# Semaphore credits and first-trip waits in the load, gate and heads blocks

A Trainium2 kernel in raw Bass, reviewed for correctness before it was run.

## The reference

~~~python
import jax, jax.numpy as jnp
from jax import lax
import numpy as np
D_MODEL = 2048
BATCH = 1
SEQ = 1024
DEPTH = 1
CHUNK = 64
LEFT_CHUNKS = 8
N_BAND = LEFT_CHUNKS + 1
HEAD_DIM = 128
D_MIX = D_MODEL
D_A = D_MIX // 2
D_B = D_MIX - D_A
H_A = D_A // HEAD_DIM
H_B = D_B // HEAD_DIM
REL_CLIP = 128
H_IDX = 8
D_IDX = 64
TOPK_MAX = 256
Q_BLOCK = 128
D_PLE = 256
ROPE_THETA = 10000.0
LN_EPS = 1e-5
NEG = -1e30
ALPHA = (2.0 * DEPTH) ** 0.25
BETA = (8.0 * DEPTH) ** -0.25
SPLIT_SIZES = (D_A, D_A, D_A, D_A, D_B, HEAD_DIM, HEAD_DIM, D_B, H_IDX * D_IDX, D_IDX, H_IDX)
V_PARTS = (2, 6)
D_IN = sum(SPLIT_SIZES)
SPLIT_IDX = tuple(int(v) for v in np.cumsum(SPLIT_SIZES)[:-1])
kernel_name = 'hybrid_chunk_relpos_dsa_deepnorm'
def layer_norm(x, g, b):
    xf = x.astype(jnp.float32)
    mu = jnp.mean(xf, -1, keepdims=True)
    var = jnp.mean(jnp.square(xf - mu), -1, keepdims=True)
    y = (xf - mu) * lax.rsqrt(var + LN_EPS)
    return (y * g.astype(jnp.float32) + b.astype(jnp.float32)).astype(x.dtype)
def rope_tables(positions, dim):
    inv = ROPE_THETA ** (-jnp.arange(0, dim, 2, dtype=jnp.float32) / dim)
    ang = positions.astype(jnp.float32)[..., None] * inv
    ang = jnp.concatenate([ang, ang], -1)[:, :, None, :]
    return jnp.cos(ang), jnp.sin(ang)
def apply_rope(t, cos, sin):
    t1, t2 = jnp.split(t, 2, axis=-1)
    rot = jnp.concatenate([-t2, t1], -1)
    return (t.astype(jnp.float32) * cos + rot.astype(jnp.float32) * sin).astype(t.dtype)
def chunk_relpos_attention(q, k, v, rel_bias):
    Bn, S, H, Dh = q.shape
    nc = S // CHUNK
    qc = q.reshape(Bn, nc, CHUNK, H, Dh)
    def band(t):
        t = t.reshape(Bn, nc, CHUNK, H, Dh)
        tp = jnp.pad(t, ((0, 0), (LEFT_CHUNKS, 0), (0, 0), (0, 0), (0, 0)))
        return jnp.concatenate([tp[:, j:j + nc] for j in range(N_BAND)], axis=2)
    kb, vb = band(k), band(v)
    s = jnp.einsum('bnqhd,bnkhd->bnhqk', qc, kb).astype(jnp.float32) * (Dh ** -0.5)
    qi = jnp.arange(CHUNK)[:, None]
    slot = jnp.arange(N_BAND * CHUNK)[None, :]
    dist = LEFT_CHUNKS * CHUNK + qi - slot
    bias = rel_bias[:, jnp.clip(dist, -REL_CLIP, REL_CLIP) + REL_CLIP]
    key_chunk = jnp.arange(nc)[:, None] - LEFT_CHUNKS + slot // CHUNK
    s = s + bias.astype(jnp.float32)[None, None]
    s = jnp.where((key_chunk >= 0)[None, :, None, None, :], s, NEG)
    pr = jax.nn.softmax(s, axis=-1).astype(v.dtype)
    o = jnp.einsum('bnhqk,bnkhd->bnqhd', pr, vb)
    return o.reshape(Bn, S, H * Dh)
def indexed_sparse_attention(q, k, v, q_idx, k_idx, w_idx, topk):
    Bn, S = q.shape[:2]
    nb = S // Q_BLOCK
    key_pos = jnp.arange(S)
    def blockify(t):
        return jnp.moveaxis(t.reshape((Bn, nb, Q_BLOCK) + t.shape[2:]), 1, 0)
    def one_block(args):
        blk, qb, qib, wib = args
        t = blk * Q_BLOCK + jnp.arange(Q_BLOCK)
        visible_end = (t // CHUNK + 1) * CHUNK
        admissible = key_pos[None, :] < visible_end[:, None]
        dots = jnp.einsum('bqhd,bsd->bqhs', qib, k_idx).astype(jnp.float32) * (D_IDX ** -0.5)
        score = jnp.einsum('bqh,bqhs->bqs', wib.astype(jnp.float32) * (H_IDX ** -0.5), jax.nn.relu(dots))
        score = jnp.where(admissible[None], score, NEG)
        top_val, top_idx = lax.top_k(score, topk)
        sel_valid = top_val > 0.5 * NEG
        k_sel = jax.vmap(lambda kk, ii: kk[ii])(k, top_idx)
        v_sel = jax.vmap(lambda vv, ii: vv[ii])(v, top_idx)
        s = jnp.einsum('bqhd,bqkd->bhqk', qb, k_sel).astype(jnp.float32) * (HEAD_DIM ** -0.5)
        s = jnp.where(sel_valid[:, None], s, NEG)
        pr = jax.nn.softmax(s, axis=-1).astype(v.dtype)
        return jnp.einsum('bhqk,bqkd->bqhd', pr, v_sel)
    out = lax.map(one_block, (jnp.arange(nb), blockify(q), blockify(q_idx), blockify(w_idx)))
    return jnp.moveaxis(out, 0, 1).reshape(Bn, S, H_B * HEAD_DIM)
def hybrid_layer(x, p_i, rope_h, rope_i, w_in, b_in, rel_bias, w_out, w_ple, w_pg, b_pg, ln_g, ln_b, topk):
    Bn, S, _ = x.shape
    cos_h, sin_h = rope_h
    cos_i, sin_i = rope_i
    proj = x @ w_in + b_in
    qa, ka, va, ga, qb, kb, vb, gb, qi, ki, wi = jnp.split(proj, SPLIT_IDX, axis=-1)
    ya = chunk_relpos_attention(qa.reshape(Bn, S, H_A, HEAD_DIM), ka.reshape(Bn, S, H_A, HEAD_DIM),
                                va.reshape(Bn, S, H_A, HEAD_DIM), rel_bias)
    qb = apply_rope(qb.reshape(Bn, S, H_B, HEAD_DIM), cos_h, sin_h)
    kb = apply_rope(kb.reshape(Bn, S, 1, HEAD_DIM), cos_h, sin_h).reshape(Bn, S, HEAD_DIM)
    qi = apply_rope(qi.reshape(Bn, S, H_IDX, D_IDX), cos_i, sin_i)
    ki = apply_rope(ki.reshape(Bn, S, 1, D_IDX), cos_i, sin_i).reshape(Bn, S, D_IDX)
    yb = indexed_sparse_attention(qb, kb, vb, qi, ki, wi, topk)
    y = jnp.concatenate([ya * jax.nn.silu(ga), yb * jax.nn.silu(gb)], axis=-1) @ w_out
    ple = jax.nn.sigmoid(x @ w_pg + b_pg) * (p_i @ w_ple)
    return layer_norm(ALPHA * x + y + ple, ln_g, ln_b)
def setup_inputs(seed: int = 0) -> dict:
    key = jax.random.key(seed)
    ks = jax.random.split(key, 14)
    f32 = jnp.float32
    x = jax.random.normal(ks[0], (BATCH, SEQ, D_MODEL), f32)
    p = jax.random.normal(ks[1], (DEPTH, BATCH, SEQ, D_PLE), f32)
    start = jax.random.randint(ks[2], (BATCH, 1), 0, 4096, dtype=jnp.int32)
    positions = start + jnp.arange(SEQ, dtype=jnp.int32)[None, :]
    col_scale = jnp.concatenate([jnp.full((n,), BETA if i in V_PARTS else 1.0, f32)
                                 for i, n in enumerate(SPLIT_SIZES)])
    w_in = jax.random.normal(ks[3], (DEPTH, D_MODEL, D_IN), f32) * (D_MODEL ** -0.5) * col_scale
    b_in = 0.01 * jax.random.normal(ks[4], (DEPTH, D_IN), f32)
    rel_bias = 0.2 * jax.random.normal(ks[5], (DEPTH, H_A, 2 * REL_CLIP + 1), f32)
    w_out = jax.random.normal(ks[6], (DEPTH, D_MIX, D_MODEL), f32) * (D_MIX ** -0.5) * BETA
    w_ple = jax.random.normal(ks[7], (DEPTH, D_PLE, D_MODEL), f32) * (D_PLE ** -0.5) * BETA
    w_ple_gate = jax.random.normal(ks[8], (DEPTH, D_MODEL, D_MODEL), f32) * (D_MODEL ** -0.5)
    b_ple_gate = 0.01 * jax.random.normal(ks[9], (DEPTH, D_MODEL), f32)
    ln_g = 1.0 + 0.02 * jax.random.normal(ks[10], (DEPTH, D_MODEL), f32)
    ln_b = 0.01 * jax.random.normal(ks[11], (DEPTH, D_MODEL), f32)
    return {'x': x, 'p': p, 'positions': positions, 'w_in': w_in, 'b_in': b_in, 'rel_bias': rel_bias,
            'w_out': w_out, 'w_ple': w_ple, 'w_ple_gate': w_ple_gate, 'b_ple_gate': b_ple_gate,
            'ln_g': ln_g, 'ln_b': ln_b}
def reference(x, p, positions, w_in, b_in, rel_bias, w_out, w_ple, w_ple_gate, b_ple_gate, ln_g, ln_b):
    S = x.shape[1]
    topk = min(TOPK_MAX, S // 4)
    rope_h = rope_tables(positions, HEAD_DIM)
    rope_i = rope_tables(positions, D_IDX)
    for i in range(DEPTH):
        x = hybrid_layer(x, p[i], rope_h, rope_i, w_in[i], b_in[i], rel_bias[i], w_out[i], w_ple[i],
                         w_ple_gate[i], b_ple_gate[i], ln_g[i], ln_b[i], topk)
    return x
_drawn_inputs = setup_inputs
def setup_inputs(seed=0):
    import zlib
    import numpy as np
    out = dict(_drawn_inputs(seed))
    spreads = {}
    factors = {'b_in': 8.0,
     'rel_bias': 8.0,
     'w_out': 3.039,
     'b_ple_gate': 54.87,
     'ln_g': 8.197,
     'ln_b': 16.649}
    for name, (base, spread) in spreads.items():
        noise = np.random.default_rng([zlib.crc32(name.encode()), seed]).standard_normal(out[name].shape)
        drawn = base * np.exp(spread * noise) if base else spread * noise
        out[name] = __import__('jax').numpy.asarray(drawn.astype(out[name].dtype))
    for name, factor in factors.items():
        out[name] = (out[name] * factor).astype(out[name].dtype)
    return out
~~~

## The kernel before

This version passed the check below.

Parts that the change does not touch are left out, as marked.

~~~python
from contextlib import ExitStack
import numpy as np
import concourse.bass as bass
from concourse import mybir
F32 = mybir.dt.float32
F32R = mybir.dt.float32r
BF16 = mybir.dt.bfloat16
I32 = mybir.dt.int32
ALU = mybir.AluOpType
ACT = mybir.ActivationFunctionType
P = 128
SEQ = 1024
D_MODEL = 2048
D_IN = 6984
D_PLE = 256
CHUNK = 64
HEAD_DIM = 128
H_A = 8
H_B = 8
H_IDX = 8
D_IDX = 64
TOPK = 256
REL_CLIP = 128
N_REL = 2 * REL_CLIP + 1
ROPE_THETA = 10000.0
LN_EPS = 1e-5
ALPHA = 2.0 ** 0.25
NEG = -1e30
TAKEN = -3e38
KT = D_MODEL // P
ST = SEQ // P
HALF = SEQ // 2
COL = 512
BIAS_COLS = D_IN // P
COL_QA, COL_KA, COL_VA, COL_GA, COL_QB, COL_KB, COL_VB, COL_GB, COL_QI = 0, 8, 16, 24, 32, 40, 41, 42, 50
COL_KW = BIAS_COLS * P
KW = D_IDX + H_IDX
FIRST_PICKED = TOPK // P
BAND_TILES = 5
MASK_AT = [P, 0] + [2 * P + sum((j + 1) * P for j in range(FIRST_PICKED, b)) for b in range(FIRST_PICKED, ST)]
MASK_COLS = MASK_AT[-1] + SEQ
SCORE_AT = [None, None] + [m - 2 * P for m in MASK_AT[2:]]
SCORE_COLS = MASK_COLS - 2 * P
# ... lines 44 to 46 left out
ROUND = 1.5 * 2 ** 23
PI_BELOW = 3.1415925
# ... lines 49 to 51 left out
class Store:
    def __init__(self, nc, ctx):
        self.nc, self.ctx = nc, ctx
    def sb(self, name, shape, dt=F32):
        return self.ctx.enter_context(self.nc.sbuf_tensor(name, shape, dt))
    def ps(self, name, shape):
        return self.ctx.enter_context(self.nc.psum_tensor(name, shape, F32))
class Chain:
    def __init__(self, eng, sem):
        self.eng, self.sem, self.n, self.base = eng, sem, 0, 0
    def step(self, ins):
        ins.then_inc(self.sem, 1)
        self.n += 1
    def wait(self):
        hold(self.eng, self.sem, self.base + self.n)
    def link(self, ins):
        self.step(ins)
        self.wait()
    def enter(self, i, per):
        self.start, self.per, self.base, self.n = self.base + self.n, per, self.base + self.n + i * per, 0
# ... lines 72 to 80 left out
def load_block(nc, sem, m, io):
    with ExitStack() as ctx:
# ... lines 83 to 97 left out
        small_in, b_turned, b_ok = sem("small_in"), sem("b_turned"), sem("b_ok")
        x_turned, x_hi_ok, x_free = sem("x_turned"), sem("x_hi_ok"), sem("x_free")
        tab_steps, rest_ok, tab_ok, head_tab_out = sem("tab_steps"), sem("rest_ok"), sem("tab_ok"), sem("head_tab_out")
        rel_in, rel_ok, rel_out = sem("rel_in"), sem("rel_ok"), sem("rel_out")
        x_rows = io["x"].rearrange("(t p) d -> t p d", p=P)
        tables = [(0, m.sin_i, 0.0), (0, m.cos_i, 0.25), (1, head_tab[:, 0, :], 0.0), (1, head_tab[:, 1, :], 0.25)]
        with nc.Block() as block:
            @block.sync
            def _(sp):
                with sp.Fori(0, ST // 2) as i:
                    for j in range(2):
                        sp.wait_ge(x_free, 4 * (i * 2 + j))
                        sp.dma_start(x_row[:, j, :], x_rows[bass.ds(i * 2 + j, 1), :, :].rearrange("t p d -> p (t d)")) \
                            .then_inc(x_in[j], 16)
                sp.wait_ge(rel_ok, 1)
                sp.dma_start(io["rel_pad"][:, 0:3 * P - 1], rel[:, 0:3 * P - 1]).then_inc(rel_out, 16)
                sp.wait_ge(rel_out, 16)
                pad = io["rel_pad"]
                sp.dma_start(io["rel_skew"], bass.AP(tensor=pad.tensor, offset=pad.offset + P - 1,
                                                     ap=[[3 * P, H_A], [-1, P], [1, 2 * P]])).then_inc(rel_out, 16)
                sp.wait_ge(rel_out, 32)
            @block.gpsimd
            def _(pool):
                nc.gpsimd.memset(m.ident, 0.0).then_inc(ident_zero, 1)
                pool.wait_ge(ident_zero, 1)
                nc.gpsimd.affine_select(out=m.ident, in_=m.ident, compare_op=ALU.not_equal, fill=1.0, base=0,
                                        pattern=[[-1, P]], channel_multiplier=1).then_inc(ident_ok, 1)
            @block.tensor
            def _(pe):
                pe.wait_ge(ident_ok, 1)
                with pe.Fori(0, ST // 2) as i:
                    for j in range(2):
                        pe.wait_ge(x_in[j], 16 * (i + 1))
                        for g in range(4):
                            pe.wait_ge(x_free, 4 * (i * 2 + j) + g + 1)
# ... lines 133 to 158 left out
            def _(dve):
# ... lines 160 to 168 left out
                dve.wait_ge(rel_in, 16)
                nc.vector.tensor_copy(rel[:, 0:P - 1], rel[:, P - 1:P].to_broadcast([H_A, P - 1])).then_inc(rel_ok, 1)
                ch = Chain(dve, tab_steps)
                dve.wait_ge(small_in, 64)
# ... lines 173 to 193 left out
def index_block(nc, sem, m, io):
    with ExitStack() as ctx:
        st = Store(nc, ctx)
        RAW, PART = 2, 4
# ... lines 198 to 216 left out
        TILES = 5
# ... lines 218 to 220 left out
        PER_TILE = len(steps) // 4
        with nc.Block() as block:
            @block.sync
            def _(sp):
                for t, (c0, n) in enumerate(cols):
                    for c in range(4):
                        k = 4 * t + c
                        if k >= RAW:
                            sp.wait_ge(lo_ok, k - RAW + 1)
                        sp.dma_start(w_raw[:, k % RAW, :, 0:n], w_rows[c, :, :, c0:c0 + n]).then_inc(raw_in[k % RAW], 16)
                    if t == 1:
# ... lines 232 to 245 left out
            @block.gpsimd
            def _(pool):
                for k in range(4 * TILES):
                    n = cols[k // 4][1]
                    pool.wait_ge(hi_ok, k + 1)
                    nc.gpsimd.tensor_tensor(w_lo[:, k % PART, :, 0:n], w_raw[:, k % RAW, :, 0:n],
                                            f(w_hi[:, k % PART, :, 0:n]), ALU.subtract).then_inc(lo_ok, 1)
            @block.scalar
            def _(act):
# ... lines 255 to 339 left out
            def _(pe):
                def project(t):
# ... lines 342 to 344 left out
                    for c in range(4):
                        k = 4 * t + c
                        pe.wait_ge(lo_ok, k + 1)
                        for kk in range(4):
                            for h in range(2):
# ... lines 350 to 382 left out
def gate_block(nc, sem, m, io):
    with ExitStack() as ctx:
        st = Store(nc, ctx)
        SLOTS = 3
# ... lines 387 to 396 left out
        NP, NG = D_PLE // P, KT
        CH = NP + NG
        BLOCKS = D_MODEL // COL
        ROUNDS = TOPK // 8 // BLOCKS
        PICKED = ST - FIRST_PICKED
# ... lines 402 to 405 left out
        ple_done, ple_ok, gate_done, biased, sigmoid_ok, bank_free = (
            sem("ple_done"), sem("ple_ok"), sem("gate_done"), sem("g_biased"), sem("sigmoid_ok"), sem("g_bank_free"))
        term_out, pick_steps = sem("term_out"), sem("pick_steps")
        out_cols = io["gate_term"].rearrange("(t p) n -> p t n", p=P)
        with nc.Block() as block:
            @block.sync
            def _(sp):
                sp.dma_start(p_row, io["p"].rearrange("(t p) d -> p t d", p=P)).then_inc(p_in, 16)
                with sp.Fori(0, BLOCKS) as i:
                    for c in range(CH):
                        sp.wait_ge(lo_ok, i * CH + c)
                        rows = io["w_ple"][c * P:(c + 1) * P] if c < NP else io["w_pg"][(c - NP) * P:(c - NP + 1) * P]
                        sp.dma_start(w_raw[:, c % SLOTS, :], rows[:, bass.ds(i * COL, COL)]).then_inc(raw_in[c % SLOTS], 16)
                        if c == SLOTS:
                            sp.wait_ge(bank_free, (i + 1) * ST)
                            sp.dma_start(bias[:], io["b_pg"][bass.ds(i * COL, COL)].partition_broadcast(P)).then_inc(bias_in, 16)
            @block.gpsimd
            def _(pool):
                pool.sem_inc(lo_ok, SLOTS - 1)
                with pool.Fori(0, BLOCKS) as i:
                    for c in range(CH):
                        pool.wait_ge(hi_ok, i * CH + c + 1)
                        nc.gpsimd.tensor_tensor(w_lo[:, c % SLOTS, :], w_raw[:, c % SLOTS, :], f(w_hi[:, c % SLOTS, :]),
                                                ALU.subtract).then_inc(lo_ok, 1)
            @block.tensor
            def _(pe):
                pe.wait_ge(p_in, 16)
                for s in range(ST):
                    for k in range(NP):
                        last = nc.tensor.transpose(bank[s][:, bass.ts(k, P)], p_row[:, s, bass.ts(k, P)], m.ident)
                    last.then_inc(p_turned, 1)
                pe.wait_ge(p_lo_ok, ST)
                with pe.Fori(0, BLOCKS) as i:
                    for c in range(CH):
                        pe.wait_ge(lo_ok, i * CH + c + SLOTS)
                        for s in range(ST):
                            at = bass.ts(s, P)
                            if c == 0:
                                pe.wait_ge(bank_free, i * ST + s + 1)
                            if c == NP:
                                pe.wait_ge(ple_ok, i * ST + s + 1)
                            if c < NP:
                                last = matmul3(nc, bank[s][:], pt_hi[:, c, at], pt_lo[:, c, at], w_hi[:, c % SLOTS, :],
                                               w_lo[:, c % SLOTS, :], c == 0, c == NP - 1)
# ... lines 450 to 461 left out
            def _(act):
                def split_hi(i, c):
                    c, i = c % CH, i + c // CH
                    act.wait_ge(raw_in[c % SLOTS], 16 * (i * (CH // SLOTS) + c // SLOTS + 1))
                    old = c - SLOTS
                    if old % CH == NP - 1:
                        act.wait_ge(ple_done, (i + old // CH + 1) * ST)
                    elif old % CH == CH - 1:
                        if not (isinstance(i, int) and i == 0):
                            act.wait_ge(gate_done, i * ST)
                    elif old >= 0 or not (isinstance(i, int) and i == 0):
                        before = (i + old // CH) * len(counted) + counted.index(old % CH) + 1
                        act.wait_ge(chunk_used, before)
                    nc.scalar.copy(w_hi[:, c % SLOTS, :], w_raw[:, c % SLOTS, :]).then_inc(hi_ok, 1)
                def column_block(i, last):
                    for c in range(CH):
                        if c + 2 < CH or not last:
                            split_hi(i, c + 2)
                        if c == NP - 1:
                            act.wait_ge(term_out, 16 * i)
                            for s in range(ST):
                                act.wait_ge(ple_done, i * ST + s + 1)
                                nc.scalar.copy(term[:, s, :], bank[s][:]).then_inc(ple_ok, 1)
                    for s in range(ST):
                        act.wait_ge(biased, i * ST + s + 1)
                        nc.scalar.activation(bank[s][:], bank[s][:], ACT.Sigmoid).then_inc(sigmoid_ok, 1)
                    act.wait_ge(bank_free, (i + 2) * ST)
                    act.dma_start(out_cols[:, :, bass.ds(i * COL, COL)], term[:]).then_inc(term_out, 16)
                for s in range(ST):
                    act.wait_ge(p_turned, s + 1)
# ... lines 492 to 498 left out
                column_block(BLOCKS - 1, True)
                act.wait_ge(term_out, 16 * BLOCKS)
            @block.vector
            def _(dve):
# ... lines 503 to 509 left out
                def rounds(first, n):
                    group = [FIRST_PICKED + (first + j) % PICKED for j in range(n)]
                    for b in group:
                        at = m.scores[:, SCORE_AT[b]:SCORE_AT[b] + (b + 1) * P]
                        ch.step(nc.vector.max(best[:, b, :], at))
                    ch.wait()
                    for b in group:
                        at = m.scores[:, SCORE_AT[b]:SCORE_AT[b] + (b + 1) * P]
                        ch.step(nc.vector.match_replace(out=at, in_to_replace=best[:, b, :], in_values=at, imm_value=TAKEN))
                    ch.wait()
                EACH = PICKED * ROUNDS // KT
                with dve.Fori(0, BLOCKS) as i:
# ... lines 522 to 550 left out
QK_AT = [2, 4, 6, 9, 13, 17, 21, 25]
EXP_AT = [3, 5, 7, 10, 14, 18, 22, 26]
NORM_AT = [3, 5, 7, 10, 15, 19, 23, 27]
TURN_AT = [4, 6, 9, 13, 17, 21, 25, 29]
PV_AT = [6, 8, 11, 15, 20, 24, 28, 31]
ATTEND = 32
def block_rounds(b):
    return 1 + (b >= 4), b + max(0, b - 4)
HEAD_ROUNDS = sum(block_rounds(b)[0] for b in range(ST))
V_ROUNDS = 2
def heads_block(nc, sem, m, io):
    with ExitStack() as ctx:
        st = Store(nc, ctx)
        SLOTS, LEAD, KC = 4, 3, 2
        PER = KT // KC
# ... lines 566 to 592 left out
        SCALE = HEAD_DIM ** -0.5
        A_TURN, B_TURN = 4 * PER, 2 * PER
# ... lines 595 to 609 left out
        def all_turns(eng, run):
# ... lines 611 to 617 left out
            run(turn_b(H_B - 1, last=True), False)
        def wait(eng, s, value):
            if not (isinstance(value, int) and value <= 0):
                eng.wait_ge(s, value)
        def blocks_before(t, b):
            return t.head * ST + b
        def width(t, b):
# ... lines 625 to 635 left out
        with nc.Block() as block:
            @block.sync
            def _(sp):
                sp.dma_start(tab[:], io["head_tab"].rearrange("c p s -> p c s")).then_inc(tab_in, 16)
                def run(t, more):
                    for c in range(PER * len(t.tiles)):
                        role, tile, _ = t.tiles[c // PER]
                        wait(sp, lo_ok, t.chunk0 + (c - SLOTS + 1))
                        sp.dma_start(w_raw[:, c % SLOTS, :, :], w_rows[c % PER, :, :, bass.ds(tile * P, P)]) \
                            .then_inc(raw_in[c % SLOTS], 16)
                        if c == 4 and t.group == "A" and not ropes(t, "q"):
                            h = 0 if t.head is None else t.head + 1
                            wait(sp, band_ok, h)
                            sp.dma_start(toeplitz, io["rel_skew"][bass.ds(h, 1), :, :].rearrange("h p n -> p (h n)")) \
                                .then_inc(toep_in, 16)
                all_turns(sp, run)
            @block.gpsimd
            def _(pool):
                def run(t, more):
                    for c in range(PER * len(t.tiles)):
                        pool.wait_ge(hi_ok, t.chunk0 + (c + 1))
                        nc.gpsimd.tensor_tensor(w_lo[:, c % SLOTS, :, :], w_raw[:, c % SLOTS, :, :],
                                                f(w_hi[:, c % SLOTS, :, :]), ALU.subtract).then_inc(lo_ok, 1)
                        if c == 2 * PER and t.group == "A" and not ropes(t, "q"):
                            h = 0 if t.head is None else t.head + 1
                            if t.head is not None:
                                pool.wait_ge(low_ok, blocks_before(t, ST))
                            hold(pool, toep_in, (h + 1) * 16)
                            near = (BAND_TILES - 2) * P
# ... lines 665 to 667 left out
                            hold(pool, band_steps, h * 3 + 2)
                            nc.gpsimd.memset(band[CHUNK:P, 0:CHUNK], NEG).then_inc(band_steps, 1)
                            hold(pool, band_steps, h * 3 + 3)
                            nc.gpsimd.memset(band[0:CHUNK, BAND_TILES * P - CHUNK:], NEG).then_inc(band_ok, 1)
                all_turns(pool, run)
            @block.tensor
            def _(pe):
                def scores(t, b):
                    n, first = width(t, b)
                    wait(pe, exp_ok, blocks_before(t, b))
                    if b == 0:
                        pe.wait_ge(part_lo, t.parts0 if t.group == "A" else t.parts0 - 1)
                    if b == ST // 2 and t.group == "B":
                        pe.wait_ge(part_lo, t.parts0)
                    for c0 in range(0, n * P, COL):
                        c1 = min(c0 + COL, n * P)
                        at = slice(first * P + c0, first * P + c1)
                        last = matmul3(nc, s_ps[:, c0:c1], q_hi[:, bass.ts(b, P)], q_lo[:, bass.ts(b, P)], k_hi[:, at], k_lo[:, at],
                                       True, True)
                    last.then_inc(s_ok, 1)
                def turn_round(t, rnd, src_tiles):
                    wait(pe, turned_lo, rnd)
                    for j, i in enumerate(src_tiles):
                        last = nc.tensor.transpose(t_ps[:, bass.ts(j, P)], prob[:, bass.ts(i, P)], m.ident)
                    last.then_inc(turned, 1)
                def pv(t, b):
                    n, first = width(t, b)
                    rounds, before = block_rounds(b)
                    pe.wait_ge(turned_lo, t.round0 + (before + rounds))
                    wait(pe, y_ok, blocks_before(t, b))
                    for i in range(n):
                        v_at, p_at = bass.ts(first + i, P), bass.ts(i, P)
                        last = matmul3(nc, o_ps[:, 0:P], v_hi[:, v_at], v_lo[:, v_at], pt_hi[:, p_at], pt_lo[:, p_at],
                                       i == 0, i == n - 1)
                    last.then_inc(pv_ok, 1)
                def run(t, more):
                    for pos in positions(t):
                        if t.head is not None and pos < ATTEND:
                            if pos in PV_AT:
                                pv(t, PV_AT.index(pos))
                            for r in range(2):
                                if pos - r in TURN_AT:
                                    b = TURN_AT.index(pos - r)
                                    rounds, before = block_rounds(b)
                                    if r < rounds:
                                        if r == 0:
                                            pe.wait_ge(norm_ok, blocks_before(t, b + 1))
                                        turn_round(t, t.round0 + (before + r), range(4 * r, min(4 * r + 4, width(t, b)[0])))
                            if pos in QK_AT:
# ... lines 717 to 726 left out
                        if k == 0 and t.head is not None:
                            if tile == 0:
                                pe.wait_ge(v_read, t.head + 1 if t.group == "A" else H_A + 1)
                                if t.group == "B":
                                    pe.wait_ge(rope_read, t.reads0)
# ... lines 732 to 738 left out
                        c = pos // KC
                        if pos % KC == 0:
                            pe.wait_ge(lo_ok, t.chunk0 + (c + 1))
                        for h in range(2):
                            at = slice(h * COL, (h + 1) * COL)
                            last = matmul3(nc, proj[tile % 2][:, at], w_hi[:, c % SLOTS, pos % KC, :], w_lo[:, c % SLOTS, pos % KC, :],
                                           m.x_hi[:, k, at], m.x_lo[:, k, at], k == 0, k == KT - 1)
                        if pos % KC == KC - 1:
                            last.then_inc(chunk_used, 1)
                all_turns(pe, run)
            def part(role, h):
                at = slice(h * COL, (h + 1) * COL)
                return (q_hi[:, at], q_lo[:, at]) if role == "q" else (k_hi[:, at], k_lo[:, at])
            ROPE = {"q": [(26, 27, 28), (30, 30, 31)], "k": [(33, 34, 35), (36, 37, 38)]}
            PLAIN = {"q": [(27, 28), (27, 28)], "k": [(33, 34), (33, 34)]}
            @block.scalar
            def _(act):
                def split_hi(t, c):
                    act.wait_ge(raw_in[c % SLOTS], (t.raw0 + (c // SLOTS + 1)) * 16)
                    wait(act, chunk_used, t.chunk0 + (c - SLOTS + 1))
                    nc.scalar.copy(w_hi[:, c % SLOTS, :, :], w_raw[:, c % SLOTS, :, :]).then_inc(hi_ok, 1)
                def turned_part(t, rnd, dst_hi, w):
                    act.wait_ge(turned, rnd + 1)
                    nc.scalar.copy(dst_hi, t_ps[:, 0:w]).then_inc(turned_hi, 1)
                def run(t, more):
                    for pos in positions(t):
                        if pos == 1 and t.head is not None:
                            wait(act, y_out, t.head * 16)
                            hold(act, chunk_used, t.chunk0)
                            col = COL_GA + t.head if t.group == "A" else t.head + (COL_GB - H_A)
                            nc.scalar.activation(gate[:], proj[1][:], ACT.Exp, bias=m.b_neg[:, bass.ds(col, 1)], scale=-1.0) \
                                .then_inc(gate_exp, 1)
                        if t.head is not None and pos < ATTEND:
                            for r in range(2):
                                if pos - r in TURN_AT:
                                    b = TURN_AT.index(pos - r)
                                    rounds, before = block_rounds(b)
                                    if r < rounds:
                                        if r == 0:
                                            wait(act, pv_ok, blocks_before(t, b))
                                        w = min(4, width(t, b)[0] - 4 * r) * P
                                        turned_part(t, t.round0 + (before + r), pt_hi[:, 4 * r * P:4 * r * P + w], w)
                            if pos in EXP_AT:
                                b = EXP_AT.index(pos)
                                w = width(t, b)[0] * P
                                act.wait_ge(low_ok, blocks_before(t, b + 1))
                                wait(act, turned, t.round0 + block_rounds(b)[1])
                                nc.scalar.activation(prob[:, 0:w], s_ps[:, 0:w], ACT.Exp, bias=low[:, b:b + 1], scale=-1.0,
                                                     accum_out=total[:, b:b + 1]).then_inc(exp_ok, 1)
                        for role in "qk":
                            if not has(t, role):
# ... lines 790 to 793 left out
                            for h in range(2):
                                at = slice(h * COL, (h + 1) * COL)
                                number = 2 * (role == "k") + h
                                if ropes(t, role):
# ... lines 798 to 806 left out
                                    if pos == split:
                                        act.wait_ge(roped, t.reads0 + (number + 1))
                                        wait(act, s_ok, blocks_before(t, ST))
                                        nc.scalar.copy(part(role, h)[0], plain).then_inc(part_hi, 1)
                                elif pos == PLAIN[role][h][0]:
                                    if t.head is not None:
                                        act.wait_ge(s_ok, blocks_before(t, ST))
                                    hold(act, chunk_used, t.chunk0 + done // KC)
                                    nc.scalar.activation(part(role, h)[0], proj[done // KT - 1][:, at], ACT.Identity, bias=bias) \
                                        .then_inc(part_hi, 1)
                        if has(t, "v"):
                            done = role_at(t, "v")
                            r0 = t.round0 + (0 if t.head is None else HEAD_ROUNDS)
                            if pos == done + 1:
                                wait(act, turned, r0)
                                hold(act, chunk_used, t.chunk0 + done // KC)
                                nc.scalar.activation(prob[:], proj[0][:], ACT.Identity, bias=m.b_col[:, bass.ds(t.tiles[2][1], 1)]) \
                                    .then_inc(v_read, 1)
                            for r in range(V_ROUNDS):
                                if pos == done + 3 + 2 * r:
                                    if r == 0 and t.head is not None:
                                        act.wait_ge(pv_ok, blocks_before(t, ST))
                                    turned_part(t, r0 + r, v_hi[:, bass.ts(r, COL)], COL)
                        if pos % KC == 1 and pos < KT * len(t.tiles):
                            c = pos // KC + LEAD
                            if c < PER * len(t.tiles) or more:
                                split_hi(t, c)
                    if t.head is not None:
                        act.wait_ge(y_ok, blocks_before(t, ST))
                        act.dma_start(io["y"][bass.ds(t.head, 1), :, :].rearrange("h p s -> p (h s)"), gate[:]).then_inc(y_out, 16)
                first = turn_a(0, peeled=True)
                for c in range(LEAD):
                    split_hi(first, c)
                all_turns(act, run)
                act.wait_ge(y_out, (H_A + H_B) * 16)
            @block.vector
            def _(dve):
                def turned_part(rnd, dst_hi, dst_lo, w):
                    dve.wait_ge(turned_hi, rnd + 1)
                    nc.vector.tensor_tensor(dst_lo, t_ps[:, 0:w], f(dst_hi), ALU.subtract).then_inc(turned_lo, 1)
                def run(t, more):
                    for pos in positions(t):
                        if pos == 1 and t.head is not None:
                            dve.wait_ge(gate_exp, t.head + 1)
                            nc.vector.tensor_scalar(gate[:], gate[:], 1.0, None, ALU.add).then_inc(gate_steps, 1)
                            dve.wait_ge(gate_steps, t.head * 2 + 1)
                            nc.vector.reciprocal(gate[:], gate[:]).then_inc(gate_steps, 1)
                            dve.wait_ge(gate_steps, t.head * 2 + 2)
                            col = COL_GA + t.head if t.group == "A" else t.head + (COL_GB - H_A)
                            nc.vector.scalar_tensor_tensor(gate[:], proj[1][:], m.b_col[:, bass.ds(col, 1)], gate[:], ALU.add, ALU.mult) \
                                .then_inc(gate_ok, 1)
                        if t.head is not None and pos < ATTEND:
                            if pos in PV_AT:
                                b = PV_AT.index(pos)
                                dve.wait_ge(pv_ok, blocks_before(t, b + 1))
                                dve.wait_ge(gate_ok, t.head + 1)
                                nc.vector.tensor_tensor(gate[:, bass.ts(b, P)], o_ps[:, 0:P], gate[:, bass.ts(b, P)], ALU.mult) \
                                    .then_inc(y_ok, 1)
                            for r in range(2):
                                if pos - r in TURN_AT:
                                    b = TURN_AT.index(pos - r)
                                    rounds, before = block_rounds(b)
                                    if r < rounds:
                                        w = min(4, width(t, b)[0] - 4 * r) * P
                                        at = slice(4 * r * P, 4 * r * P + w)
                                        turned_part(t.round0 + (before + r), pt_hi[:, at], pt_lo[:, at], w)
                            if pos in QK_AT:
# ... lines 874 to 878 left out
                                        dve.wait_ge(band_ok, t.head + 1)
                                else:
                                    bias = m.mask[:, MASK_AT[b]:MASK_AT[b] + w]
                                hold(dve, s_ok, blocks_before(t, b + 1))
                                nc.vector.tensor_tensor_reduce(out=s_ps[:, 0:w], in0=s_ps[:, 0:w], in1=bias, scale=-SCALE, scalar=3e38,
                                                               op0=ALU.add, op1=ALU.min, accum_out=low[:, b:b + 1]).then_inc(low_ok, 1)
                            if pos in NORM_AT:
                                b = NORM_AT.index(pos)
                                w = width(t, b)[0] * P
                                dve.wait_ge(exp_ok, blocks_before(t, b + 1))
                                nc.vector.reciprocal(inv[:, b:b + 1], total[:, b:b + 1]).then_inc(inv_ok, 1)
                                dve.wait_ge(inv_ok, blocks_before(t, b + 1))
                                nc.vector.tensor_scalar(prob[:, 0:w], prob[:, 0:w], inv[:, b:b + 1], None, ALU.mult).then_inc(norm_ok, 1)
                        for role in "qk":
                            if not has(t, role):
                                continue
                            col = [c for r, c, _ in t.tiles if r == role][0]
                            done = role_at(t, role)
                            for h in range(2):
# ... lines 898 to 912 left out
                                elif pos == PLAIN[role][h][1]:
                                    dve.wait_ge(part_hi, t.parts0 + (number + 1))
                                    nc.vector.scalar_tensor_tensor(lo, proj[done // KT - 1][:, at], m.b_col[:, bass.ds(col, 1)], f(hi),
                                                                   ALU.add, ALU.subtract).then_inc(part_lo, 1)
                        if has(t, "v"):
                            r0 = t.round0 + (0 if t.head is None else HEAD_ROUNDS)
                            for r in range(V_ROUNDS):
                                if pos == role_at(t, "v") + 3 + 2 * r:
                                    turned_part(r0 + r, v_hi[:, bass.ts(r, COL)], v_lo[:, bass.ts(r, COL)], COL)
                all_turns(dve, run)
class Mem:
    pass
def out_block(nc, sem, m, io):
    with ExitStack() as ctx:
        st = Store(nc, ctx)
        RAW, SLOTS, STAGES = 2, 4, 4
        w_raw = st.sb("ow_raw", [P, RAW, COL])
        w_hi = st.sb("ow_hi", [P, SLOTS, COL], F32R)
        w_lo = st.sb("ow_lo", [P, SLOTS, COL], F32R)
        stage = st.sb("stage", [P, STAGES, COL])
        NS = HALF // P
# ... lines 934 to 948 left out
        CH = 2 * KT
# ... lines 950 to 953 left out
        with nc.Block() as block:
            @block.sync
            def _(sp):
# ... lines 957 to 960 left out
                for it in range(4):
                    half, pair = it // 2, it % 2
                    for k in range(KT):
# ... lines 964 to 968 left out
                        for cb in range(2):
                            n = it * CH + 2 * k + cb
                            if n >= RAW:
                                sp.wait_ge(lo_ok, n - RAW + 1)
                            sp.dma_start(w_raw[:, n % RAW, :], w_rows[k, :, pair * 2 * COL + cb * COL:pair * 2 * COL + (cb + 1) * COL]) \
                                .then_inc(raw_in[n % RAW], 16)
# ... lines 975 to 990 left out
            @block.gpsimd
            def _(pool):
                with pool.Fori(0, 4 * CH // SLOTS) as i:
                    for c in range(SLOTS):
                        pool.wait_ge(hi_ok, i * SLOTS + c + 1)
                        nc.gpsimd.tensor_tensor(w_lo[:, c, :], w_raw[:, c % RAW, :], f(w_hi[:, c, :]), ALU.subtract).then_inc(lo_ok, 1)
            @block.tensor
            def _(pe):
                for half in range(2):
                    with pe.Fori(2 * half, 2 * half + 2) as it:
                        for k in range(KT):
                            pe.wait_ge(stage_used, y_item(half, k) + 1)
                            for cb in range(2):
                                slot = (2 * k + cb) % SLOTS
                                pe.wait_ge(lo_ok, it * CH + (2 * k + cb + 1))
                                for s in range(NS):
                                    at = bass.ts(half * NS + s, P)
# ... lines 1008 to 1016 left out
            def _(act):
                def split_hi(it, c):
# ... lines 1019 to 1021 left out
                    if old >= 0:
                        o_it, o_c = old // CH, old % CH
                        if o_c >= CH - 2:
                            act.wait_ge(out_done, o_it * 2 * NS + (o_c - CH + 3) * NS)
                        else:
                            act.wait_ge(chunk_used, o_it * (CH - 2) + o_c + 1)
                    nc.scalar.copy(w_hi[:, n % SLOTS, :], w_raw[:, n % RAW, :]).then_inc(hi_ok, 1)
                def root(half, s):
# ... lines 1030 to 1044 left out
            def _(dve):
# ... lines 1046 to 1067 left out
                def statistics(half, s):
                    for c in range(D_MODEL // COL):
                        ch.step(nc.vector.bn_stats(stats[:, s, c, :], row[:, s, bass.ts(c, COL)]))
                    ch.wait()
                    ch.link(nc.vector.bn_aggr(mean_var[:, s, :], stats[:, s, :, :]))
                    nc.vector.tensor_scalar(dev[:, s, 0:1], mean_var[:, s, 1:2], LN_EPS, None, ALU.add).then_inc(root_in, 1)
# ... lines 1074 to 1101 left out
def hybrid_layer_kernel(nc, io):
    m = Mem()
    with ExitStack() as ctx:
        def sem(name):
            return ctx.enter_context(nc.semaphore(name))
# ... lines 1107 to 1132 left out
def kernel(x, p, positions, w_in, b_in, rel_bias, w_out, w_ple, w_ple_gate, b_ple_gate, ln_g, ln_b):
# ... lines 1134 to 1144 left out
    for name, a in arrays.items():
        a = np.ascontiguousarray(a)
        feeds[f"in_{name}"] = a
        io[name] = nc.dram_tensor(f"in_{name}", a.shape, mybir.dt.from_np(a.dtype), kind="ExternalInput").ap()
    for name, shape in {"head_tab": (2, P, SEQ), "gate_term": (SEQ, D_MODEL), "rel_pad": (H_A, 3 * P), "rel_skew": (H_A, P, 2 * P),
                        "y": (H_A + H_B, HEAD_DIM, SEQ)}.items():
        io[name] = nc.dram_tensor(f"scratch_{name}", shape, F32, kind="Internal").ap()
    io["out"] = nc.dram_tensor("out_dram", (SEQ, D_MODEL), F32, kind="ExternalOutput").ap()
# ... lines 1153 to 1156 left out
~~~

## The change

The change removes the waits whose threshold is zero on a loop's first trip, so that every remaining wait names a value some increment must reach. The load block peels its first two row loads out of the loop. The gate block raises its starting credit on `lo_ok`, and the heads block gives `exp_ok`, `y_ok`, `pv_ok` and `y_out` one starting credit each, with every threshold shifted to match. The data flow and the required order of the work stay as they were.

~~~diff
--- before.py
+++ after.py
@@ -103,9 +103,11 @@
         tables = [(0, m.sin_i, 0.0), (0, m.cos_i, 0.25), (1, head_tab[:, 0, :], 0.0), (1, head_tab[:, 1, :], 0.25)]
         with nc.Block() as block:
             @block.sync
             def _(sp):
-                with sp.Fori(0, ST // 2) as i:
+                for j in range(2):
+                    sp.dma_start(x_row[:, j, :], x_rows[j]).then_inc(x_in[j], 16)
+                with sp.Fori(1, ST // 2) as i:
                     for j in range(2):
                         sp.wait_ge(x_free, 4 * (i * 2 + j))
                         sp.dma_start(x_row[:, j, :], x_rows[bass.ds(i * 2 + j, 1), :, :].rearrange("t p d -> p (t d)")) \
                             .then_inc(x_in[j], 16)
@@ -412,17 +414,17 @@
             def _(sp):
                 sp.dma_start(p_row, io["p"].rearrange("(t p) d -> p t d", p=P)).then_inc(p_in, 16)
                 with sp.Fori(0, BLOCKS) as i:
                     for c in range(CH):
-                        sp.wait_ge(lo_ok, i * CH + c)
+                        sp.wait_ge(lo_ok, i * CH + c + 1)
                         rows = io["w_ple"][c * P:(c + 1) * P] if c < NP else io["w_pg"][(c - NP) * P:(c - NP + 1) * P]
                         sp.dma_start(w_raw[:, c % SLOTS, :], rows[:, bass.ds(i * COL, COL)]).then_inc(raw_in[c % SLOTS], 16)
                         if c == SLOTS:
                             sp.wait_ge(bank_free, (i + 1) * ST)
                             sp.dma_start(bias[:], io["b_pg"][bass.ds(i * COL, COL)].partition_broadcast(P)).then_inc(bias_in, 16)
             @block.gpsimd
             def _(pool):
-                pool.sem_inc(lo_ok, SLOTS - 1)
+                pool.sem_inc(lo_ok, SLOTS)
                 with pool.Fori(0, BLOCKS) as i:
                     for c in range(CH):
                         pool.wait_ge(hi_ok, i * CH + c + 1)
                         nc.gpsimd.tensor_tensor(w_lo[:, c % SLOTS, :], w_raw[:, c % SLOTS, :], f(w_hi[:, c % SLOTS, :]),
@@ -436,9 +438,9 @@
                     last.then_inc(p_turned, 1)
                 pe.wait_ge(p_lo_ok, ST)
                 with pe.Fori(0, BLOCKS) as i:
                     for c in range(CH):
-                        pe.wait_ge(lo_ok, i * CH + c + SLOTS)
+                        pe.wait_ge(lo_ok, i * CH + c + 1 + SLOTS)
                         for s in range(ST):
                             at = bass.ts(s, P)
                             if c == 0:
                                 pe.wait_ge(bank_free, i * ST + s + 1)
@@ -477,9 +479,10 @@
                     for c in range(CH):
                         if c + 2 < CH or not last:
                             split_hi(i, c + 2)
                         if c == NP - 1:
-                            act.wait_ge(term_out, 16 * i)
+                            if not (isinstance(i, int) and i == 0):
+                                act.wait_ge(term_out, 16 * i)
                             for s in range(ST):
                                 act.wait_ge(ple_done, i * ST + s + 1)
                                 nc.scalar.copy(term[:, s, :], bank[s][:]).then_inc(ple_ok, 1)
                     for s in range(ST):
@@ -673,9 +676,9 @@
             @block.tensor
             def _(pe):
                 def scores(t, b):
                     n, first = width(t, b)
-                    wait(pe, exp_ok, blocks_before(t, b))
+                    pe.wait_ge(exp_ok, blocks_before(t, b) + 1)
                     if b == 0:
                         pe.wait_ge(part_lo, t.parts0 if t.group == "A" else t.parts0 - 1)
                     if b == ST // 2 and t.group == "B":
                         pe.wait_ge(part_lo, t.parts0)
@@ -693,9 +696,9 @@
                 def pv(t, b):
                     n, first = width(t, b)
                     rounds, before = block_rounds(b)
                     pe.wait_ge(turned_lo, t.round0 + (before + rounds))
-                    wait(pe, y_ok, blocks_before(t, b))
+                    pe.wait_ge(y_ok, blocks_before(t, b) + 1)
                     for i in range(n):
                         v_at, p_at = bass.ts(first + i, P), bass.ts(i, P)
                         last = matmul3(nc, o_ps[:, 0:P], v_hi[:, v_at], v_lo[:, v_at], pt_hi[:, p_at], pt_lo[:, p_at],
                                        i == 0, i == n - 1)
@@ -744,8 +747,9 @@
                             last = matmul3(nc, proj[tile % 2][:, at], w_hi[:, c % SLOTS, pos % KC, :], w_lo[:, c % SLOTS, pos % KC, :],
                                            m.x_hi[:, k, at], m.x_lo[:, k, at], k == 0, k == KT - 1)
                         if pos % KC == KC - 1:
                             last.then_inc(chunk_used, 1)
+                pe.sem_inc(pv_ok, 1)
                 all_turns(pe, run)
             def part(role, h):
                 at = slice(h * COL, (h + 1) * COL)
                 return (q_hi[:, at], q_lo[:, at]) if role == "q" else (k_hi[:, at], k_lo[:, at])
@@ -762,9 +766,9 @@
                     nc.scalar.copy(dst_hi, t_ps[:, 0:w]).then_inc(turned_hi, 1)
                 def run(t, more):
                     for pos in positions(t):
                         if pos == 1 and t.head is not None:
-                            wait(act, y_out, t.head * 16)
+                            act.wait_ge(y_out, (t.head + 1) * 16)
                             hold(act, chunk_used, t.chunk0)
                             col = COL_GA + t.head if t.group == "A" else t.head + (COL_GB - H_A)
                             nc.scalar.activation(gate[:], proj[1][:], ACT.Exp, bias=m.b_neg[:, bass.ds(col, 1)], scale=-1.0) \
                                 .then_inc(gate_exp, 1)
@@ -774,9 +778,9 @@
                                     b = TURN_AT.index(pos - r)
                                     rounds, before = block_rounds(b)
                                     if r < rounds:
                                         if r == 0:
-                                            wait(act, pv_ok, blocks_before(t, b))
+                                            act.wait_ge(pv_ok, blocks_before(t, b) + 1)
                                         w = min(4, width(t, b)[0] - 4 * r) * P
                                         turned_part(t, t.round0 + (before + r), pt_hi[:, 4 * r * P:4 * r * P + w], w)
                             if pos in EXP_AT:
                                 b = EXP_AT.index(pos)
@@ -824,22 +828,24 @@
                                     .then_inc(v_read, 1)
                             for r in range(V_ROUNDS):
                                 if pos == done + 3 + 2 * r:
                                     if r == 0 and t.head is not None:
-                                        act.wait_ge(pv_ok, blocks_before(t, ST))
+                                        act.wait_ge(pv_ok, blocks_before(t, ST) + 1)
                                     turned_part(t, r0 + r, v_hi[:, bass.ts(r, COL)], COL)
                         if pos % KC == 1 and pos < KT * len(t.tiles):
                             c = pos // KC + LEAD
                             if c < PER * len(t.tiles) or more:
                                 split_hi(t, c)
                     if t.head is not None:
-                        act.wait_ge(y_ok, blocks_before(t, ST))
+                        act.wait_ge(y_ok, blocks_before(t, ST) + 1)
                         act.dma_start(io["y"][bass.ds(t.head, 1), :, :].rearrange("h p s -> p (h s)"), gate[:]).then_inc(y_out, 16)
+                act.sem_inc(exp_ok, 1)
+                act.sem_inc(y_out, 16)
                 first = turn_a(0, peeled=True)
                 for c in range(LEAD):
                     split_hi(first, c)
                 all_turns(act, run)
-                act.wait_ge(y_out, (H_A + H_B) * 16)
+                act.wait_ge(y_out, (H_A + H_B + 1) * 16)
             @block.vector
             def _(dve):
                 def turned_part(rnd, dst_hi, dst_lo, w):
                     dve.wait_ge(turned_hi, rnd + 1)
@@ -857,9 +863,9 @@
                                 .then_inc(gate_ok, 1)
                         if t.head is not None and pos < ATTEND:
                             if pos in PV_AT:
                                 b = PV_AT.index(pos)
-                                dve.wait_ge(pv_ok, blocks_before(t, b + 1))
+                                dve.wait_ge(pv_ok, blocks_before(t, b + 1) + 1)
                                 dve.wait_ge(gate_ok, t.head + 1)
                                 nc.vector.tensor_tensor(gate[:, bass.ts(b, P)], o_ps[:, 0:P], gate[:, bass.ts(b, P)], ALU.mult) \
                                     .then_inc(y_ok, 1)
                             for r in range(2):
@@ -884,9 +890,9 @@
                                                                op0=ALU.add, op1=ALU.min, accum_out=low[:, b:b + 1]).then_inc(low_ok, 1)
                             if pos in NORM_AT:
                                 b = NORM_AT.index(pos)
                                 w = width(t, b)[0] * P
-                                dve.wait_ge(exp_ok, blocks_before(t, b + 1))
+                                dve.wait_ge(exp_ok, blocks_before(t, b + 1) + 1)
                                 nc.vector.reciprocal(inv[:, b:b + 1], total[:, b:b + 1]).then_inc(inv_ok, 1)
                                 dve.wait_ge(inv_ok, blocks_before(t, b + 1))
                                 nc.vector.tensor_scalar(prob[:, 0:w], prob[:, 0:w], inv[:, b:b + 1], None, ALU.mult).then_inc(norm_ok, 1)
                         for role in "qk":
@@ -918,8 +924,9 @@
                             r0 = t.round0 + (0 if t.head is None else HEAD_ROUNDS)
                             for r in range(V_ROUNDS):
                                 if pos == role_at(t, "v") + 3 + 2 * r:
                                     turned_part(r0 + r, v_hi[:, bass.ts(r, COL)], v_lo[:, bass.ts(r, COL)], COL)
+                dve.sem_inc(y_ok, 1)
                 all_turns(dve, run)
 class Mem:
     pass
 def out_block(nc, sem, m, io):
~~~

## The check

The check is the build for the chip, then a run in the instruction-level simulator with its race detector on. The run must end, and the outputs must be finite and agree with the reference within bounds. The ways it can end:

A. it passes
B. a data race: two accesses to the same memory (SBUF, PSUM or DRAM) that nothing orders, a PSUM bank conflict among them
C. a semaphore race: a wait that different increments can meet, or an increment or clear that is not ordered with a wait and can change what the wait sees
D. deadlock or hang: instructions wait on each other for ever, whether the build finds the cycle, the simulator stops, or the run times out
E. NaN or inf turns up in an output or on the way
F. wrong values: finite, but they differ from the reference by more than the check allows
G. a read of memory that was never written or still holds another tile's data, or an access out of bounds
H. the build refuses the kernel: no space, an operand or instruction that the hardware rules do not allow, or a check of the builder such as low-precision accumulation
I. the chip stops the program with an error

## The review, before the run

The diff moves no data and changes no operand. The review therefore asks whether every shifted threshold still means the same number of real completions, and whether each credit can be mistaken for a completion.

**`x_free` and `x_in` in the load block.** The two peeled DMAs fill both `x_row` slots, which are fresh. Each adds 16 to its own `x_in[j]`, and the loop from 1 adds three more. PE's `16 * (i + 1)` therefore sees the same totals over four trips. Tiles 2 to 7 keep `4 * (i * 2 + j)`. The removed waits guarded slots with no earlier reader. `x_rows[j]` is `[P, D_MODEL]`, matching `x_row[:, j, :]`.

**`lo_ok` in the gate block.** CH is 18 and SLOTS is 3, so slot numbering stays aligned across trips. For chunk n, SP formerly needed credit 2 plus real to reach n, so real ≥ n−2. It now needs 3 plus real to reach n+1, again real ≥ n−2, which means chunk n−3 has left `w_raw`. PE formerly needed n+3 with credit 2 and now needs n+4 with credit 3; both mean real ≥ n+1. Pool issues the credit before its loop, so SP's first wait, for 1, cannot hang.

**`term_out`.** Only the literal `i == 0` case loses its wait, and `term` has no DMA in flight then. Later column blocks still wait for `16 * i` before overwriting it.

**`exp_ok`.** ACT adds one before any turn. PE's `blocks_before(t, b) + 1` still means all earlier exponentials have read `s_ps`. DVE's `blocks_before(t, b + 1) + 1` still includes block b's own exponential before it reads `total` and `prob`.

**`pv_ok`.** PE adds one before `all_turns`. There are three visible waiters: ACT before refilling `pt_hi`, ACT before refilling `v_hi`, and DVE before reading `o_ps`. All gained one. On head 0, block 0, DVE needs 2, so the credit alone cannot let it read an unwritten `o_ps`.

**`y_ok`.** DVE adds one. PE's reuse of `o_ps` gained one. ACT's wait before the `y` store became `blocks_before(t, ST) + 1`: 9 for head 0, which is eight real products.

**`y_out`.** This deserves the least trust, because a sequencer credit and DMA completions now share a semaphore. The Trainium skill's page "DMA: Bandwidth & Descriptors" advises a dedicated semaphore that is zero at first DMA use, with waits at multiples of 16. `act.sem_inc(y_out, 16)` departs from the zero start but keeps the multiples.

The counts hold. Head h waits for `(h + 1) * 16`, so head 0 passes on the credit, and head 1 needs 32, which is the whole first store. The final wait is 17 × 16 = 272: the credit plus sixteen stores. Each head waits for the previous store before rewriting `gate`, so two stores are never in flight on this semaphore. Partial completions of a later store cannot fill in for an earlier one. The credit precedes the first store in ACT's program order.

**Semaphore races.** Each credit comes from the engine that produces, or issues, the later increments, and is placed before them. `pool.sem_inc(lo_ok, SLOTS - 1)` already used this form in the passing version. No clear is added.

**Deadlock.** All four heads credits are issued before the first wait of their engine's turns. The turn with `t.head is None` skips attention, so it consumes and adds nothing on these semaphores.

**Buffers, banks and numerics.** Real completion counts are unchanged, so the PSUM handoffs on `s_ps`, `o_ps` and `t_ps` keep their order. Arithmetic and initialisation are untouched.

The remaining risks are a waiter in the omitted lines that was not shifted, or a checker that dislikes a credited DMA semaphore. The visible producer and consumer pairs are complete, and the omitted spans appear to concern rope, band and projection handoffs.

A 82%, B 3%, C 6%, D 2%, E 0.5%, F 1%, G 1%, H 4%, I 0.5%.

Forecast: A

## The result

The version passed the check.

## Which parts matter

Each of these was run through the same check:

- the change without its part at lines 424 to 481 (from `pool.sem_inc(lo_ok, SLOTS - 1)`) of the kernel before: passed the check
- the change without its part at lines 677 to 748 (from `wait(pe, exp_ok, blocks_before(t, b))`) of the kernel before: deadlocked ("DeadlockException: Deadlock detected! / simulate(): machine quiescent with 7 timeline(s) still parked — deadlock: /   core 0 I-11879: parked on SemWait { wait: SyncWait { sync_type: semaphore, id: 159, ant_name: Some("hw_lo_ok"), wait_mode: sem_ge_reg, wait_value: None, wait_reg: Some("SP_tmp_3556") }, receive_overhead_ns: 0 }")
- the change without its part at lines 828 to 841 (from `act.wait_ge(pv_ok, blocks_before(t, ST))`) of the kernel before: deadlocked ("DeadlockException: Deadlock detected! / simulate(): machine quiescent with 7 timeline(s) still parked — deadlock: /   core 0 I-11872: parked on SemWait { wait: SyncWait { sync_type: semaphore, id: 159, ant_name: Some("hw_lo_ok"), wait_mode: sem_ge_reg, wait_value: None, wait_reg: Some("SP_tmp_3538") }, receive_overhead_ns: 0 }")

## Why

On each semaphore whose credit it adds or raises, the change keeps the number of real completions behind each visible wait as it was, and gives the credit that lets the first trip through. The two deadlocked runs show that, in the heads block, raised waits must not be left without their credits.

**`pv_ok`.** `pe.sem_inc(pv_ok, 1)` precedes `all_turns(pe, run)`, and the two ACT waits and the one DVE wait all gained one. Leaving out the PE part (lines 677 to 748) removes this credit and keeps the raised waits on it; it also restores PE's old waits on `exp_ok` and `y_ok`, which ask for one less. That run deadlocked, and the printed code gives a cycle in the first turn with a head, taken as head 0:
- At position 4, ACT reaches `act.wait_ge(pv_ok, blocks_before(t, b) + 1)`, a wait for 1, before its copy in `turned_part`.
- At position 4, DVE's `turned_part` waits for `turned_hi`, which that copy raises.
- At position 6, PE's `pv(t, 0)` waits for `turned_lo`, which DVE raises. Only then does PE give the first real `pv_ok`.

ACT thus waits for PE, PE for DVE, and DVE for ACT.

**`y_out` and `exp_ok`.** Leaving out lines 828 to 841 removes `act.sem_inc(exp_ok, 1)` and `act.sem_inc(y_out, 16)`, and that run deadlocked too. Two waits can each explain it:
- At position 1, ACT waits for `(t.head + 1) * 16`, which is 16 for head 0. The only other increments in the printed code come from ACT's own `dma_start` to `io["y"]`, after all positions of that turn.
- At position 2, PE's `scores(t, 0)` waits for `exp_ok` to reach 1. ACT's exponential follows at position 3 and needs `low_ok`, which DVE gives after PE's `s_ok`.

The run does not separate the two.

In both runs the printed waiter is on `hw_lo_ok`, with an SP register. A likely reading is SP stalled on `wait(sp, lo_ok, t.chunk0 + (c - SLOTS + 1))`, after ACT stopped at its wait and issued no more `split_hi`. The message does not name the semaphore that closes the cycle.

**Counts with the change whole.** Head h needs `(h + 1) * 16` on `y_out`: the credit plus h finished stores. The final wait for 272 is the credit plus sixteen stores. DVE's `blocks_before(t, b + 1) + 1` on `exp_ok` still includes block b's own exponential. Without that last one, the credit alone would let DVE read `total` for block 0 early (not run).

PE's wait on `exp_ok` has a second guard in the printed code. For b from 1, `QK_AT[b]` equals `TURN_AT[b - 1]`, and the turn comes first at that position and waits for `norm_ok`, which follows the earlier exponential.

**`lo_ok` in the gate block.** With credit 3, SP before chunk n waits for n + 1, and PE waits for n + 4. The real counts are n − 2 and n + 1, as before. Leaving out lines 424 to 481 keeps SP's raised wait but restores credit 2 and PE's old threshold. SP then needs n − 1 real completions, which is stricter, while PE still needs n + 1, and that run passed. It also restored the wait for `16 * i` on `term_out`, so its guard is not needed for this check. The reverse mixture, credit 3 with SP's old wait, would let SP load `w_raw` one chunk too early (not run).

**Load block.** Both peeled loads fill slots that no earlier trip used, and each `x_in[j]` still receives four increments of 16.

Not settled: which single shifted wait is needed, whether the load-block part matters, and what lies in the lines left out.

## On a chip

The pass leaves open whether a credit of 16 on `y_out` is sound on a chip: the Trainium skill's page "DMA: Bandwidth & Descriptors" says that a semaphore for DMA must be 0 at its first DMA use, and here it is not. The same page supports the waits at multiples of 16, and the code keeps one store at a time on that semaphore. Nothing shown is a chip run.

## The review in hindsight

The forecast was right. The deciding step was to take the credits off each threshold and count real completions, as in "Head h waits for `(h + 1) * 16`, so head 0 passes on the credit, and head 1 needs 32", together with the check that "All four heads credits are issued before the first wait of their engine's turns." The two deadlocked runs bear that out: with PE's or ACT's credits gone and other engines' or earlier raised waits on them kept, the run stops before it ends.

Listing every visible waiter of `pv_ok` and `y_ok` mattered as well, since one unshifted wait would have meant one completion fewer.

One detail went unsaid. For the second peeled load the removed `x_free` wait had a threshold of 4, not 0, so the fresh-slot argument is what closes it. The review made that argument, so its conclusion stands.

## What to carry to other kernels

When a semaphore gets a starting credit, list every wait on it and write each threshold as credit plus real completions; the real part must not shrink. Check also whether DMAs increment that semaphore, since the skill's rule is that it be 0 at its first DMA use. A raised wait without its credit can deadlock on the first trip, as two of the runs here did, while a smaller credit that only makes a producer wait longer can still pass. In a deadlock, the semaphore that the tool prints may be a downstream one, so follow the parked engine back to the first wait that nothing can meet.
